# A change to a kernel

A Trainium2 kernel in Tile for eight cores. Each change is traced through the code before it is run; then its result is given, and at the end why.

## The inputs

From the reference program:

~~~python
D_MODEL = 1024
BATCH = 1
SEQ = 256
DEPTH = 2
CTX_LEN = 256
GRID_W = 64
N_DIFF_HEADS = 4
DIFF_HEAD_DIM = 64
DIFF_V_DIM = 2 * DIFF_HEAD_DIM
DIFF_WIDTH = N_DIFF_HEADS * DIFF_V_DIM
ROPE_FREQS = DIFF_HEAD_DIM // 4
ROPE_THETA = 10000.0
Q_BLOCK = 128
POOL_WINDOWS = (2, 4, 8, 16)
N_POOL_GROUPS = len(POOL_WINDOWS)
POOL_GROUP_DIM = D_MODEL // 8
POOL_WIDTH = N_POOL_GROUPS * POOL_GROUP_DIM
MIX_WIDTH = DIFF_WIDTH + POOL_WIDTH
MIX_IN_WIDTH = 3 * DIFF_WIDTH + POOL_WIDTH
CONV_WIDTH = 31
CONV_CH = D_MODEL
D_FF = 2816
N_MOD = 9
N_EVEN = (DEPTH + 1) // 2
N_ODD = DEPTH // 2
ALPHA = (2.0 * DEPTH) ** 0.25
BETA = (8.0 * DEPTH) ** -0.25
FFN_HALF = 0.5
LN_EPS = 1e-5
kernel_name = 'hybrid_diffattn_pool_conformer_dit'
_first_inputs = setup_float32
~~~

The reference program's inputs, by name, type and shape, before any split over the cores:

~~~text
x: bfloat16 [1, 256, 1024]
c: bfloat16 [1, 1024]
ctx: bfloat16 [1, 256, 1024]
c_ctx: bfloat16 [1024]
w_ada: bfloat16 [2, 1024, 9216]
b_ada: bfloat16 [2, 9216]
ln_g: bfloat16 [2, 3, 1024]
ln_b: bfloat16 [2, 3, 1024]
w_ffn_in: bfloat16 [2, 2, 1024, 5632]
w_ffn_out: bfloat16 [2, 2, 2816, 1024]
w_mix_in: bfloat16 [1, 1024, 2048]
w_mix_out: bfloat16 [1, 1024, 1024]
lam_q1: bfloat16 [1, 64]
lam_k1: bfloat16 [1, 64]
lam_q2: bfloat16 [1, 64]
lam_k2: bfloat16 [1, 64]
subln_g: bfloat16 [1, 128]
w_pool: bfloat16 [1, 4, 128, 128]
pool_scale: bfloat16 [1, 512]
w_c1: bfloat16 [1, 1024, 2048]
b_c1: bfloat16 [1, 2048]
w_dw: bfloat16 [1, 31, 1024]
b_dw: bfloat16 [1, 1024]
conv_ln_g: bfloat16 [1, 1024]
conv_ln_b: bfloat16 [1, 1024]
w_c2: bfloat16 [1, 1024, 1024]
b_c2: bfloat16 [1, 1024]
~~~

## The kernel

This version passes the check below. Parts that the changes do not touch are left out, as marked.

~~~python
import math
from contextlib import ExitStack
import ml_dtypes
import numpy as np
import concourse.bass as bass
from concourse import mybir
F32 = mybir.dt.float32
I32 = mybir.dt.int32
BF = mybir.dt.bfloat16
ALU = mybir.AluOpType
AF = mybir.ActivationFunctionType
AX = mybir.AxisListType
# ... lines 13 to 19 left out
def _rope_tables():
# ... lines 21 to 24 left out
    axis, pair, f = (p // 32) % 2, (p // 16) % 2, p % 16
# ... lines 26 to 30 left out
def _pool_bands():
    out = np.zeros((8, 2, 128, 128), np.float32)
    for r in range(8):
        win, half = (2, 4, 8, 16)[r % 4], r // 4
# ... lines 35 to 42 left out
def kernel(tc, ins, outs):
# ... lines 44 to 48 left out
    c_rope = nc.inline_tensor(np.concatenate([cosT, sinT], 1), name="c_rope")
# ... lines 50 to 52 left out
    with ExitStack() as es:
        sb = es.enter_context(tc.sbuf_pool(name="sb", bufs=1))
        wk = es.enter_context(tc.sbuf_pool(name="wk", bufs=2))
        pm = es.enter_context(tc.psum_pool(name="pm", bufs=3))
        py = es.enter_context(tc.psum_pool(name="py", bufs=2))
        pz = es.enter_context(tc.psum_pool(name="pz", bufs=2))
        pst = es.enter_context(tc.psum_pool(name="pst", bufs=1))
        def T(shape, dt, name):
            return sb.tile(shape, dt, name=name)
        def PS(shape, dt=F32, name="mm"):
            return pm.tile(shape, dt, name=name, tag="mm")
# ... lines 64 to 69 left out
        V, A, PE = nc.vector, nc.scalar, nc.tensor
        m0 = T([128, 16, 2], F32, "m0")
        m1a = T([128, 24, 2], F32, "m1a")
        m1b = T([128, 32, 2], F32, "m1b")
        m2 = T([128, 72, 2], F32, "m2")
        evs = [[T([128, 9, 4, 16], BF, f"ev{i}_{h}") for h in range(2)] for i in range(4)]
        a2as = [[T([128, 8, 4, 16], BF, f"a2a{i}_{h}") for h in range(2)] for i in range(4)]
        rsr = [T([128, 8, 16], F32, f"rsr{i}") for i in range(4)]
        mixr = T([128, 8, 2, 16], BF, "mixr")
        convr = T([128, 8, 2, 16], BF, "convr")
        outr = [T([128, 4, 256], BF, f"outr{i}") for i in range(2)]
        cc = es.enter_context(tc.collective(
            replica_groups=G8,
            shared_outs=[t[:] for t in [m0, m1a, m1b, m2, mixr, convr] + rsr + outr + sum(evs + a2as, [])],
            sems=64))
        es.enter_context(tc.manual_schedule(engines={ET.PE, ET.SP, ET.DVE, ET.Activation, ET.Pool}))
        nsem = [0]
# ... lines 87 to 103 stand in the diff
            return evs[i][k // 4][:, :, k % 4, :]
        def put_shift(i, b):
            for h in range(2):
                V.tensor_copy(out=evs[i][h][:, 8], in_=bc(b[:, 4 * h:4 * h + 4], 16))
        mats = T([128, 2, 128], BF, "mats")
        stC = T([16, 128], BF, "stC")
        stG = T([32, 128], BF, "stG")
        stH = T([32, 128], BF, "stH")
        stA = T([128, 128], BF, "stA")
        stB = T([128, 128], BF, "stB")
# ... lines 114 to 116 left out
        V.memset(stB[:], 0.0)
        A.dma_start(out=mats[:], in_=c_mats[:])
        A.dma_start(out=stC[0:8, :], in_=ins["c"][:, :].rearrange("o (r f) -> (o r) f", f=128))
        A.dma_start(out=stC[8:16, :], in_=ins["c_ctx"][:].rearrange("(r f) -> r f", f=128))
        A.preload_act_table(AF.Silu)
        adA = wk.tile([128, 8, 1152], BF, name="adA", tag="ada", bufs=1)
        ad0, ad1a, ad1b = adA[:, :, 0:256], adA[:, :, 256:640], adA[:, :, 640:1152]
# ... lines 124 to 126 left out
        def ada_src(l, off, n):
            return ada[l].rearrange("(k p) n -> p k n", p=128)[:, :, bass.ds(pid * n + off, n)]
        def dma(out, in_, after=None):
            d = nc.sync.dma_start(out=out, in_=in_)
            if after is not None:
                tc.add_manual_dep(d.ins, after.ins.name,
                                  mybir.DependencyInfo(mybir.DependencyClass.Sync, mybir.DependencyReason.DATA),
                                  reason="release this group of loads")
            return d
# ... lines 136 to 143 left out
        class Ffn:
# ... lines 145 to 149 left out
            def load1(self, kk, g, after=None):
                dma(self.w1[:, kk:kk + 4, g, :], self.src[:, kk:kk + 4, g, :], after)
            def load2(self, after=None, j0=0, j1=3):
                if j0 < min(j1, 2):
                    dma(self.w2[:, j0:min(j1, 2), :], self.so[128 * j0:128 * min(j1, 2), :].rearrange("(j p) n -> p j n", p=128), after)
                    after = None
# ... lines 156 to 161 left out
        W = [Ffn(0, 0)]
        W[0].load1(0, 0)
        W[0].load1(4, 0)
        ident = mats[:, 0, :]
# ... lines 166 to 171 left out
        def warm(n):
            ps = PS([128, 512])
            for _ in range(n):
                PE.matmul(ps[:], lhsT=junk[:, 0:128], rhs=junk[:], start=True, stop=True)
# ... lines 176 to 190 left out
        for dst, src in ((stA[18:66, :], ins["ln_g"][:].rearrange("l i (k f) -> (l i k) f", f=128)),
                         (stA[66:114, :], ins["ln_b"][:].rearrange("l i (k f) -> (l i k) f", f=128)),
                         (stA[114:122, :], ins["b_c2"][0].rearrange("(k f) -> k f", f=128)),
                         (stA[122:123, :], ins["subln_g"][:])):
            A.dma_start(out=dst, in_=src)
        class ModVec:
            def __init__(self, adw, ntile, bias, dst, pool=None):
                self.adw, self.n, self.bias, self.dst = adw, ntile, bias, dst
                self.ps = (pool or pm).tile([128, ntile, 2], F32, name="mod", tag="z" if pool else "mm")
            def mm(self, lo, hi):
                for t in range(lo, hi):
                    for k in range(8):
                        PE.matmul(self.ps[:, t, :], lhsT=self.adw[:, k, t * 128:(t + 1) * 128], rhs=silc[:, :, k],
                                  start=(k == 0), stop=(k == 7))
            def send(self):
                loc = wk.tile([128, self.n, 2], F32, name="mloc", tag=f"mloc{self.n}", bufs=1)
                r = V.tensor_tensor(out=loc[:], in0=self.ps[:], in1=bc(self.bias, 2), op=ALU.add)
                allgather(self.dst[:].rearrange("p (r t) s -> p r t s", r=8), loc[:], "R p t s -> S p R t s")
                return r
        def modvec(adw, ntile, bias, dst):
            mod = ModVec(adw, ntile, bias, dst)
            mod.mm(0, ntile)
            return mod.send()
        s0 = T([128, 8, 2], F32, "s0")
        def to_T(src, a, hi=None, lo=None):
            ps = [pool.tile([128, 4, 128], BF, name="xT", tag=tag) for pool, tag in (lo or (pm, "mm"), hi or (py, "y"))]
# ... lines 217 to 219 left out
        def mod_in(xt, s):
            hm = wk.tile([128, 8, 128], BF, name="hm", tag="hm", bufs=4)
# ... lines 222 to 237 left out
        class Chunk:
            def __init__(self, rhs, w, recv, rs=None, shift=False):
                self.rhs, self.w, self.recv, self.rs, self.shift = rhs, w, recv, rs, shift
            def g_mm(self, j, gu, ks=range(8)):
                m = 96 if j == 2 else 128
                if j == 0 and gu == 0 and 0 in ks:
                    self.a = wk.tile([128, 3, 128], BF, name="act", tag="act")
                    self.ps = {}
                if gu == 0 and 0 in ks:
                    self.ps[j] = PS([128, 2, 144 if self.shift else 128])
                for k in ks:
                    PE.matmul(self.ps[j][0:m, gu, :], lhsT=self.w.w1[:, k, gu, j * 128:j * 128 + m], rhs=self.rhs(k),
                              start=(gu == 0 and k == 0), stop=(k == 7), skip_group_check=True)
            def silu(self, j):
# ... lines 252 to 258 left out
                if self.shift:
                    if j == 0:
                        self.w.bias = wk.tile([128, 3, 2], F32, name="bw", tag="bw")
                    V.tensor_copy(out=self.w.bias[0:m, j, :], in_=self.ps[j][0:m, :, 128])
                self.sc[j] = wk.tile([128, 2, 128], F32, name="sc", tag="sc", bufs=3)
                V.tensor_tensor(out=self.sc[j][0:m], in0=self.ps[j][0:m, :, 0:128], in1=bk(self.rs[0:m], 2), op=ALU.mult)
                A.activation(self.sl[j][0:m, :], self.sc[j][0:m, 0, :], AF.Silu, bias=self.w.bias[0:m, j, 0:1])
            def mul(self, j):
                m = 96 if j == 2 else 128
                if self.rs is None:
                    V.tensor_tensor(out=self.a[0:m, j, :], in0=self.sl[j][0:m, :], in1=self.ps[j][0:m, 1, :], op=ALU.mult)
                else:
                    V.scalar_tensor_tensor(out=self.a[0:m, j, :], in0=self.sc[j][0:m, 1, :], scalar=self.w.bias[0:m, j, 1:2],
                                           in1=self.sl[j][0:m, :], op0=ALU.add, op1=ALU.mult)
            def mm1x(self, j):
                for ks in (range(4), range(4, 8)):
                    for gu in range(2):
                        self.g_mm(j, gu, ks)
            def mm1(self, j, mul=True):
                self.mm1x(j)
                self.silu(j)
                if mul:
                    self.mul(j)
            def mm2(self, js, ds=range(8)):
                if 0 in js and 0 in ds:
                    self.ys = [py.tile([128, 4, 128], F32, name="y", tag="y") for _ in range(2)]
                for j in js:
                    for d in ds:
                        m = 96 if j == 2 else 128
                        self.end = PE.matmul(self.ys[d // 4][:, d % 4, :], lhsT=self.w.w2[0:m, j, d * 128:(d + 1) * 128], rhs=self.a[0:m, j, :],
                                             start=(j == 0 and d % 4 == 0), stop=(j == 2), skip_group_check=True)
            def send(self, mid=None):
                s = sem()
                inc = 0
                for hh in range(2):
                    if hh == 1 and mid is not None:
                        mid()
# ... lines 296 to 302 stand in the diff
                    for r in range(8):
                        PE.matmul(self.zt[:, 4 * h:4 * h + 4, :].rearrange("p k t -> p (k t)"), lhsT=ident,
                                  rhs=self.recv[h][:, r].rearrange("p k t -> p (k t)"), start=(r == 0), stop=(r == 7))
            def fold_vec(self, g, hres, hook=None):
                self.ln = Norm(self.zt[:], 16, g, hres, hook)
        class Norm:
            rs_op = [None]
            def __init__(self, y, n, g=None, hres=None, hook=None):
                self.n = n
                self.zbq = wk.tile([128, 8, 2, n], BF, name="zbq", tag=f"zbq{n}")
# ... lines 313 to 327 left out
            def stats(self):
                n = self.n
                self.st = pst.tile([128, 2, n], F32, name="st", tag="st")
                for k in range(8):
                    PE.matmul(self.st[:].rearrange("p i t -> p (i t)"), lhsT=ones[:], rhs=self.zbq[:, k].rearrange("p i t -> p (i t)"),
                              start=(k == 0), stop=(k == 7))
# ... lines 334 to 362 left out
            def out(self, o, b, then=(None, None)):
                hs = (slice(0, 4), slice(4, 8))
                for h in hs:
                    V.tensor_tensor(out=self.zg[:, h], in0=self.zg[:, h], in1=bk(self.rs, 4), op=ALU.mult)
                if self.last is not None:
                    self.last()
                for h, f in zip(hs, then):
                    self.done = V.tensor_tensor(out=o[:, h], in0=self.zg[:, h], in1=bc(b[:, h], self.n), op=ALU.add)
                    if f is not None:
                        f()
# ... lines 373 to 377 left out
            def send_early(self, gb, ev, rsd, hooks=()):
                hooks = dict(hooks)
                run = lambda k: hooks[k]() if k in hooks else None
                hm = wk.tile([128, 8, self.n], BF, name="hmo", tag=f"hmo{self.n}")
                self.center()
                gain = lambda h: V.tensor_tensor(out=hm[:, 4 * h:4 * h + 4], in0=self.zc[:, 4 * h:4 * h + 4], in1=bc(gb[0][:, 4 * h:4 * h + 4], self.n), op=ALU.mult)
                self.sub()
                self.mu()
                for h, f in enumerate((self.mu2, self.var)):
                    self.sent = gain(h)
                    allgather(ev[h][:, 0:8], hm[:, 4 * h:4 * h + 4], "R p k t -> S p R k t")
                    if h == 0:
                        run("z")
                    f()
                run("g")
                for i, _ in enumerate(rsqrt(self.rs, self.q[0], self.q[2:4])):
                    run(i)
                self.done = self.rs_op[0]
                return lambda: allgather(rsd[:], self.rs, "R p t -> S p R t")
# ... lines 397 to 404 stand in the diff
            return T([128, 8], F32, f"v8_{nv[0]}")
        xt = [to_T(xs, 0)]
        psG = PS([128, 32], BF)
        PE.transpose(psG[:], stG[:], ident[0:32, 0:32])
        vG = T([128, 5], F32, "vG")
        V.tensor_copy(out=vG[:], in_=psG[:, 0:5])
        loc = modvec(ad0, 2, vG[:, 0:2], m0)
        xt.append(to_T(xs, 1, lo=(pz, "z")))
        warm(3)
        W[0].load1(0, 1, loc)
        W[0].load1(4, 1)
        W[0].load2()
        dma(stA[123:124, :], ins["pool_scale"][:, bass.ds(hd * 128, 128)])
# ... lines 418 to 423 left out
        V.tensor_scalar(out=s0[:], in0=m0[:, 8:16, :], scalar1=1.0, scalar2=None, op0=ALU.add)
        hml, hl = [], []
# ... lines 426 to 429 left out
        latB = Chunk(lambda k: hml[1][:, k, :], W[0], a2as[1])
        for gu in range(2):
# ... lines 432 to 439 left out
        wmi = T([128, 8, 4, 128], BF, "wmi")
        srcm = ins["w_mix_in"][0].rearrange("(k p) (g n) -> p k g n", p=128, g=4)[:, :, :, bass.ds(hd * 128, 128)]
        rope = T([128, 2, 256], F32, "rope")
# ... lines 443 to 445 left out
        def mod_affine(li, shift, scale):
            g, b = vec8(), vec8()
            V.scalar_tensor_tensor(out=g[:], in0=scale, scalar=1.0, in1=lng[:, li * 8:li * 8 + 8], op0=ALU.add, op1=ALU.mult)
            V.scalar_tensor_tensor(out=b[:], in0=scale, scalar=1.0, in1=lnb[:, li * 8:li * 8 + 8], op0=ALU.add, op1=ALU.mult)
            V.tensor_tensor(out=b[:], in0=b[:], in1=shift, op=ALU.add)
            return g, b
        vA = T([128, 128], F32, "vA")
        lng, lnb = vA[:, 18:66], vA[:, 66:114]
# ... lines 454 to 476 stand in the diff
                ln.stats()
            cur.mm1x(1)
            def first():
                cur.silu(0)
                cur.silu(1)
                cur.mul(0)
                cur.mul(1)
            if ln is not None:
                cur.mm1x(2)
                then(ln, {"g": first, 0: lambda: cur.silu(2), 3: lambda: cur.mul(2)})()
                for j in range(3):
                    cur.mm2((j,))
                cur.send()
                return
            cur.silu(0)
            cur.silu(1)
            prev.fold_mm()
            prev.fold_vec(g, hres, lambda: cur.mul(0))
            cur.mul(1)
            cur.mm1x(2)
            cur.mm2((0,), range(4))
            prev.ln.stats()
            cur.silu(2)
            mid = then(prev.ln, {"z": lambda: cur.mul(2)})
            cur.mm2((0,), range(4, 8))
            cur.mm2((1,))
            cur.mm2((2,))
            cur.send(mid)
# ... lines 505 to 515 stand in the diff
            mv["g0l"] = gate(0, m1a[:, 0:8, 0], 0.5)
            mv["g0c"] = gate(1, m1a[:, 0:8, 1], 0.5)
        hmc, hc, xct = [], [], []
        flat = T([128, 4, 8, 128], BF, "flat")
        def flatten(ev, i):
            for h in range(2):
                V.tensor_copy(out=flat[:, i, 4 * h:4 * h + 4].rearrange("p k (r t) -> p k r t", r=8), in_=ev[h][:, 0:8].rearrange("p r k t -> p k r t"))
        def ctx_in(a, hi):
            t = to_T(cs, a, hi)
            hmc.append(mod_in(t, 1))
            hc.append(own_resid(t, f"hc{a}", (0,)))
            xct.append(t)
        h1 = T([128, 8, 2, 16], F32, "h1")
        def first():
            mod00()
# ... lines 531 to 548 stand in the diff
            dma(lamv[:, i, :], ins[nm][0, :].partition_broadcast(128))
        dma(stB[0:8, :], ins["conv_ln_g"][0].rearrange("(k f) -> k f", f=128))
        dma(stB[8:16, :], ins["conv_ln_b"][0].rearrange("(k f) -> k f", f=128))
        dma(stB[16:47, :], ins["w_dw"][0][:, bass.ds(pid * 128, 128)])
# ... lines 553 to 580 stand in the diff
            V.scalar_tensor_tensor(out=nlam[:], in0=lame[:, 1:2], scalar=-LAM0, in1=lame[:, 0:1], op0=ALU.add, op1=ALU.subtract)
            return nlam
        def proj(out, g, ev):
            for k in range(8):
                i = PE.matmul(out, lhsT=wmi[:, k, g, :], rhs=ek(ev, k), start=(k == 0), stop=(k == 7))
            return i
        qT = T([128, 128], BF, "qT")
        kT = T([128, 4, 128], BF, "kT")
        vs = T([128, 4, 128], BF, "vs")
        us = T([128, 2, 128], BF, "us")
        psq = pz.tile([128, 2, 128], F32, name="psq", tag="z")
        rcol = T([128, 1], F32, "rcol")
        bv = T([128, 128], F32, "bv")
        def lat_k(a):
            pk = PS([128, 128])
            proj(pk[:], 1, a)
            raw = wk.tile([128, 128], BF, name="raw", tag="raw")
            A.copy(out=raw[:], in_=pk[:])
            t1 = wk.tile([128, 128], F32, name="rt1", tag="rt1")
# ... lines 600 to 602 left out
        def rotate(raw):
            pr = PS([128, 128])
            PE.matmul(pr[:], lhsT=mats[:, 1, :], rhs=raw[:], start=True, stop=True)
            return pr
        def rope_sin(pr, sin):
            t2 = wk.tile([128, 128], F32, name="rt2", tag="rt2")
            V.tensor_tensor(out=t2[:], in0=pr[:], in1=sin, op=ALU.mult)
            return t2
        def rope_add(out, t1, t2):
            V.tensor_tensor(out=out, in0=t1[:], in1=t2[:], op=ALU.add)
        def lat_vu(a):
            pv = PS([128, 256])
            for k in range(8):
                i = PE.matmul(pv[:], lhsT=flat[:, a, k, :], rhs=wmi[:, k, 2:4, :].rearrange("p g n -> p (g n)"),
                              start=(k == 0), stop=(k == 7))
            A.copy(out=vs[:, a, :], in_=pv[:, 0:128])
            A.copy(out=us[:, a, :], in_=pv[:, 128:256])
            return i
        def ctx_k(a):
            pk = PS([128, 128])
            i = proj(pk[:], 1, a)
            A.copy(out=kT[:, a, :], in_=pk[:])
            return i
        def ctx_v3():
            pv = pz.tile([128, 128], F32, name="pv3", tag="z")
            for k in range(8):
                PE.matmul(pv[:], lhsT=flat[:, 3, k, :], rhs=wmi[:, k, 2, :], start=(k == 0), stop=(k == 7))
            V.scalar_tensor_tensor(out=vs[:, 3, :], in0=pv[:], scalar=rcol[:], in1=bv[:], op0=ALU.mult, op1=ALU.add)
        def ctx_k3():
            pk = PS([128, 144])
            for k in range(8):
                PE.matmul(pk[:], lhsT=wmi[:, k, 1, :], rhs=ekx(3, k), start=(k == 0), stop=(k == 7))
            bk3 = T([128, 1], F32, "bk3")
            V.tensor_copy(out=bk3[:], in_=pk[:, 128:129])
            kr = T([128, 128], F32, "kr")
            V.tensor_tensor(out=kr[:], in0=pk[:, 0:128], in1=rs3, op=ALU.mult)
            V.tensor_scalar(out=kT[:, 3, :], in0=kr[:], scalar1=bk3[:], scalar2=None, op0=ALU.add)
        def ctx_v(a):
            pv = pz.tile([128, 128], F32, name="pv2", tag="z")
            for k in range(8):
# ... lines 643 to 704 stand in the diff
        for tt in range(2):
# ... lines 706 to 747 stand in the diff
        A.activation(rr[:, 2:3], rr[:, 1:2], AF.Exp, scale=-0.5)
        A.preload_act_table(AF.Silu)
        on = T([128, 128], BF, "on")
        V.tensor_scalar(out=on[:], in0=o1[:], scalar1=rr[:, 2:3], scalar2=1.0 - LAM0, op0=ALU.mult, op1=ALU.mult)
        pot = PS([128, 128], BF)
        PE.transpose(pot[:], on[:], ident)
# ... lines 754 to 766 stand in the diff
            def mm(out, r, ds):
                for d in ds:
                    for k in range(8):
                        PE.matmul(out[:, d, :], lhsT=w[:, k, d * 128:(d + 1) * 128], rhs=r(k), start=(k == 0), stop=(k == 7))
            def norm(a, ps):
                lns.append(Norm(ps, 16, g5, hres[:, :, a, :]))
            def send(a):
                (nwarm[a] if callable(nwarm[a]) else lambda: warm(nwarm[a]))()
                lns[a].send_early(gb, evs[pair + a], rsr[pair + a])()
            if rhs(0, None) is not None:
                ps = pz.tile([128, 8, 32], F32, name="ysq", tag="z")
                mm(ps, lambda k: rhs(k, None), range(8))
                warm(3)
                for a in range(2):
# ... lines 781 to 790 stand in the diff
                mm(pss[1], lambda k: rhs(k, 2), range(6))
                norm(0, pss[0][:])
                lns[0].stats()
                mm(pss[1], lambda k: rhs(k, 2), range(6, 8))
                send(0)
                norm(1, pss[1][:, :, 16:32])
            return lns
        mixv = mixr[:].rearrange("p (c h) x t -> p h x c t", c=2)
        h2 = T([128, 8, 2, 16], F32, "h2")
        for i in range(2):
            V.tensor_scalar(out=lnA[:, i, :], in0=vA[:, 18 + 48 * i:66 + 48 * i], scalar1=ALPHA, scalar2=None, op0=ALU.mult)
        for a, c in enumerate((latA, latB)):
            resid(h1[:, :, a, :], c.ln, 0)
        lnm = square_mm(wmo, lambda k, a: mixv[:, k % 4, k // 4], m1b[:, 0:8, 0], h1, gb, 0, (0,))
        def chunks(w, pair, recv):
            return [Chunk(lambda k, a=a: (ek if a else ekx)(pair + a, k), w, a2as[recv + a], rsr[pair + a][:].rearrange("p r t -> p (r t)"), a == 0)
                    for a in range(2)]
        def early(gb, i):
            return lambda ln, hooks: ln.send_early(gb, evs[i], rsr[i], hooks)
        f2 = chunks(W[1], 0, 0)
        f3 = chunks(W[2], 2, 2)
# ... lines 812 to 827 stand in the diff
        W[2].load2(f2[1].sent)
        resid(h3[:, :, 0, :], f2[0].ln, 2)
        wc1 = T([128, 8, 2, 128], BF, "wc1")
        srcc = ins["w_c1"][0].rearrange("(k p) (g n) -> p k g n", p=128, g=2)[:, :, :, bass.ds(pid * 128, 128)]
        wc2 = wk.tile([128, 8, 1024], BF, name="wc2", tag="wsq", bufs=1)
        srcw = ins["w_c2"][0].rearrange("(k p) n -> p k n", p=128)
        g3 = gate(3, m2[:, 16:24, 0], 0.5)
        gb3 = mod_affine(3, m2[:, 24:32, 0], m2[:, 32:40, 0])
        put_shift(0, gb3[1])
        rslot(f3[0], f2[1], g2, h2[:, :, 1, :], early(gb2, 3))
        for g in range(2):
            dma(wc1[:, :, g, :], srcc[:, :, g, :], f3[0].sent if g == 0 else None)
        resid(h3[:, :, 1, :], f2[1].ln, 2)
# ... lines 841 to 851 left out
        def glu_mm(a):
            pa = PS([128, 2, 128 if a else 144])
            for h in range(2):
                for g in range(2):
                    for k in range(4 * h, 4 * h + 4):
                        PE.matmul(pa[:, g, :], lhsT=wc1[:, k, g, :], rhs=(ek if a else ekx)(a, k), start=(g == 0 and k == 0), stop=(k == 7),
                                  skip_group_check=True)
# ... lines 859 to 861 left out
            sc = wk.tile([128, 2, 128], F32, name="sc", tag="sc", bufs=3)
# ... lines 863 to 901 left out
        V.tensor_tensor(out=acc[0][:], in0=acc[0][:], in1=acc[1][:], op=ALU.add)
        V.tensor_scalar(out=zcv[:, 0:7, 0, :], in0=pc0[:, 0:112].rearrange("p (s t) -> p s t", t=16), scalar1=bdw, scalar2=None, op0=ALU.add)
        V.tensor_tensor(out=zcv[:, 7, 0, :], in0=pc[:, 0:16], in1=acc[0][:, 0:16], op=ALU.add)
        mk = V.tensor_tensor(out=zcv[:, :, 1, :], in0=pc[:, 16:144].rearrange("p (s t) -> p s t", t=16),
# ... lines 906 to 917 left out
        V.tensor_tensor(out=cq[:, 4:8], in0=cv[:, 4:8], in1=cv[:, 4:8], op=ALU.mult)
# ... lines 919 to 925 left out
        V.tensor_copy(out=cn[:, 3, :], in_=cst[:, 0, :])
# ... lines 927 to 931 left out
        V.tensor_tensor(out=cn[:, 2, :], in0=cn[:, 3, :], in1=cn[:, 3, :], op=ALU.mult)
        V.scalar_tensor_tensor(out=cn[:, 0, :], in0=cst[:, 1, :], scalar=EPS, in1=cn[:, 2, :], op0=ALU.add, op1=ALU.subtract)
        for i, _ in enumerate(rsqrt(cn[:, 1, :], cn[:, 0, :], (cn[:, 2, :], cn[:, 3, :]))):
            (lambda: cmul(0), lambda: None, lambda: None, lambda: None)[i]()
        cact = T([128, 2, 8, 16], BF, "cact")
        for a in range(2):
            V.tensor_tensor(out=cz[a][:], in0=cz[a][:], in1=bk(cn[:, 1, 16 * a:16 * a + 16], 8), op=ALU.mult)
            V.tensor_tensor(out=cz[a][:], in0=cz[a][:], in1=bc(vB[:, 8:16], 16), op=ALU.add)
            A.activation(cact[:, a], cz[a][:], AF.Silu)
# ... lines 941 to 943 left out
        gb = mod_affine(4, m2[:, 48:56, 0], m2[:, 56:64, 0])
        g4 = gate(4, m2[:, 64:72, 0], 0.5)
        put_shift(2, gb[1])
        h5 = T([128, 8, 2, 16], F32, "h5")
        lnc = square_mm(wc2, lambda k, a: None if a is None else cact[:, a, k, :] if a < 2 else cact[:, :, k, :], m2[:, 40:48, 0], h4b, gb, 2, (2,))
        f4 = chunks(W[3], 2, 0)
        brow = T([64, 256], BF, "brow")
        diag = T([64, 16], F32, "diag")
# ... lines 952 to 962 stand in the diff
            col = wk.tile([64, 1], F32, name="fcol", tag="fcol")
            ln.center()
            ln.mu()
            ln.sub()
            ln.mu2()
            gain = lambda i: V.tensor_tensor(out=fin[:, i], in0=ln.zc[:].rearrange("p (q i) t -> p i q t", i=2)[:, i],
                                             in1=bc(lng[:, 40:48].rearrange("p (q i) -> p i q", i=2)[:, i], 16), op=ALU.mult)
# ... lines 970 to 975 left out
            V.tensor_tensor(out=sc[:, 0:16], in0=ln.q[2][0:64, :], in1=diag[:], op=ALU.mult)
            next(steps)
            next(steps)
            V.scalar_tensor_tensor(out=sc[:, 16:32], in0=ln.q[3][0:64, :], scalar=RC, in1=sc[:, 0:16], op0=ALU.add, op1=ALU.mult, accum_out=col[:])
            return fin, col
        def emit(fc, a):
            fin, col = fc
            fsb = wk.tile([64, 256], BF, name="fsb", tag="fsb")
            pf = PS([64, 2, 128], BF)
            for i in range(2):
                PE.transpose(pf[:, i, :], fin[:, i].rearrange("p q t -> p (q t)"), ident)
            V.scalar_tensor_tensor(out=fsb[:], in0=pf[:].rearrange("p i f -> p (i f)"), scalar=col[:], in1=brow[:], op0=ALU.mult, op1=ALU.add)
# ... lines 988 to 996 stand in the diff
        def final(ln, hook):
            hook["z"]()
            fins.append(finish(ln))
        rslot(f4[1], f4[0], g4, h5[:, :, 0, :], final)
        fin0, = fins
        emit(fin0, 0)
        f4[1].fold_mm()
        f4[1].fold_vec(g4, h5[:, :, 1, :])
        f4[1].ln.stats()
        emit(finish(f4[1].ln), 1)
~~~

## The check

Each version is built for the chip and then run in the instruction-level simulator with its race detector on. The run must end, and the outputs must be finite and agree with the reference within bounds. A version can fail by a data race, a semaphore race, a deadlock, NaN or inf, wrong values, a read of memory that it has not written, or a refusal by the build. The simulator fills memory that was never written with NaN and refuses most reads of bytes that still belong to an earlier tile. Tile gives a tile its slot at its first write; tiles of one tag take their slots in the order in which the code first writes them, while other ready work may be reordered; a deadlock over slots is found when the kernel is built.

## Change 1, to the kernel above

~~~diff
--- before.py
+++ after.py
@@ -87,17 +87,14 @@
         def sem():
             nsem[0] += 1
             return cc.sems[nsem[0] - 1]
-        arrivals = []
-        def arrive(s, inc, dst):
-            arrivals.append(cc.wait_inc(s, inc, acquire=dst).ins.name)
         def allgather(dst, src, pat):
             s = sem()
             inc = cc.remote_dma_broadcast_einops(dst, src, remote_sem=s, repeat=pat)
-            arrive(s, inc, [dst])
+            cc.wait_inc(s, inc, acquire=[dst])
         def alltoall(dst, src, pat):
             s = sem()
             inc = cc.remote_dma_broadcast_einops(dst, src, remote_sem=s, rearrange=pat)
-            arrive(s, inc, [dst])
+            cc.wait_inc(s, inc, acquire=[dst])
         def ek(i, k):
             return evs[i][k // 4][:, 0:8, k % 4, :]
         def ekx(i, k):
@@ -296,7 +293,7 @@
                     part = wk.tile([128, 8, 4, 16], BF, name="part", tag=f"part{hh}")
                     self.sent = A.copy(out=part[:], in_=self.ys[hh][:].rearrange("p k (s t) -> p s k t", s=8))
                     inc += cc.remote_dma_broadcast_einops(self.recv[hh][:], part[:], remote_sem=s, rearrange="R p S k t -> S p R k t")
-                arrive(s, inc, [t[:] for t in self.recv])
+                cc.wait_inc(s, inc, acquire=[t[:] for t in self.recv])
             def fold_mm(self):
                 self.zt = pz.tile([128, 8, 16], F32, name="z", tag="z")
                 for h in range(2):
@@ -397,8 +394,13 @@
             def send(self, gb, ev, hooks=()):
                 hm = wk.tile([128, 8, self.n], BF, name="hmo", tag=f"hmo{self.n}")
                 self.norm(gb[0][:], hooks)
-                self.out(hm[:], gb[1][:], [
-                    lambda h=h: allgather(ev[h][:, 0:8], hm[:, 4 * h:4 * h + 4, :], "R p k t -> S p R k t") for h in range(2)])
+                self.out(hm[:], gb[1][:])
+                def go():
+                    s, inc = sem(), 0
+                    for h in range(2):
+                        inc += cc.remote_dma_broadcast_einops(ev[h][:, 0:8], hm[:, 4 * h:4 * h + 4, :], remote_sem=s, repeat="R p k t -> S p R k t")
+                    cc.wait_inc(s, inc, acquire=[ev[h][:, 0:8] for h in range(2)])
+                return go
         nv = [0]
         def vec8():
             nv[0] += 1
@@ -454,23 +456,31 @@
         lnA = T([128, 2, 48], F32, "lnA")
         def resid(out, ln, li, eng=V):
             ln.again(out, lnA[:, 0, li * 8:li * 8 + 8], lnA[:, 1, li * 8:li * 8 + 8], eng)
-        def slot(cur, prev, g, hres, gb, ev, early=(), nwarm=0):
-            for j in range(2):
-                cur.mm1(j, j == 0)
-                if len(early) > j:
-                    early[j]()
+        def slot(cur, prev, g, hres, gb, ev, early=()):
+            cur.mm1(0)
+            for gu in range(2):
+                cur.g_mm(1, gu, range(4))
+            if early:
+                early[0]()
+            for gu in range(2):
+                cur.g_mm(1, gu, range(4, 8))
+            cur.silu(1)
+            for f in early[1:]:
+                f()
             prev.fold_mm()
             prev.fold_vec(g() if callable(g) else g, hres, lambda: cur.mul(1))
             if xct:
                 own_resid(xct.pop(), None, (1,), hc[-1])
-            cur.mm1(2, False)
+            cur.mm1x(2)
+            cur.mm2((0,), range(4))
             prev.ln.stats()
-            prev.ln.send(gb() if callable(gb) else gb, ev, {0: lambda: cur.mul(2)})
-            cur.mm2((0, 1))
+            cur.silu(2)
+            go = prev.ln.send(gb() if callable(gb) else gb, ev, {0: lambda: cur.mul(2)})
+            cur.mm2((0,), range(4, 8))
+            cur.mm2((1,))
             cur.mm2((2,))
             cur.send()
-            if nwarm:
-                warm(nwarm)
+            go()
         def rslot(cur, prev=None, g=None, hres=None, then=None, ln=None, stats=True):
             cur.mm1x(0)
             if ln is not None and stats:
@@ -505,11 +515,13 @@
         mv = {}
         vH = T([128, 13], F32, "vH")
         def mod00():
-            mv["loc"] = modvec(ad1a, 3, vG[:, 2:5], m1a)
-            psA = PS([128, 128], BF)
+            mod = ModVec(ad1a, 3, vG[:, 2:5], m1a, pz)
+            mod.mm(0, 3)
+            mv["loc"] = mod.send()
+            psA = pst.tile([128, 128], BF, name="psA", tag="st")
             PE.transpose(psA[:], stA[:], ident)
             V.tensor_copy(out=vA[:], in_=psA[:])
-            psH = PS([128, 32], BF)
+            psH = py.tile([128, 32], BF, name="psH", tag="y")
             PE.transpose(psH[:], stH[:], ident[0:32, 0:32])
             V.tensor_copy(out=vH[:], in_=psH[:, 0:13])
         def mod0():
@@ -531,18 +543,20 @@
             for kk in range(0, 8, 4):
                 dma(ad1b[:, kk:kk + 4, :], ada_src(0, 5120, 512)[:, kk:kk + 4], mv["loc"] if kk == 0 else None)
             dma(wmi[:, :, 1, :], srcm[:, :, 1, :])
-            dma(wmi[:, :, 0, :], srcm[:, :, 0, :])
-            ctx_in(0, (pz, "z"))
         def gbl0():
             mv["gbl"] = mod_affine(0, m1a[:, 8:16, 0], m1a[:, 16:24, 0])
             return mv["gbl"]
         slot(latB, latA, lambda: mv["g0l"], hl[0][:], gbl0, evs[0],
-             early=(first, mod0))
+             early=(first, lambda: ctx_in(0, (pz, "z")), mod0))
         g0l, g0c, gbl = (mv[n] for n in ("g0l", "g0c", "gbl"))
         gbc = mod_affine(0, m1a[:, 8:16, 1], m1a[:, 16:24, 1])
-        for g in (2, 3):
-            dma(wmi[:, :, g, :], srcm[:, :, g, :], latB.sent if g == 2 else None)
-        dma(rope[:], c_rope[:, :].rearrange("p (a t) -> p a t", a=2))
+        for g in (0, 2, 3):
+            dma(wmi[:, :, g, :], srcm[:, :, g, :], latB.sent if g == 0 else None)
+        ctxA = Chunk(lambda k: hmc[0][:, k, :], W[0], a2as[2])
+        ctxB = Chunk(lambda k: hmc[1][:, k, :], W[0], a2as[3])
+        slot(ctxA, latB, g0l, hl[1][:], gbl, evs[1],
+             early=(lambda: None, lambda: ctx_in(1, (pz, "z"))))
+        dma(rope[:], c_rope[:, :].rearrange("p (a t) -> p a t", a=2), ctxA.sent)
         dma(band[:], c_band[bass.ds(pid, 1)].rearrange("o a p t -> p (o a) t"))
         dma(wpl[:], ins["w_pool"][0, bass.ds(hd, 1)].rearrange("o c d -> (o c) d"))
         for i, nm in enumerate(("lam_q1", "lam_k1", "lam_q2", "lam_k2")):
@@ -553,28 +567,20 @@
         dma(stB[56:57, :], ins["b_c1"][:, bass.ds(pid * 128, 128)])
         dma(stB[57:58, :], ins["b_c1"][:, bass.ds(pid * 128 + 1024, 128)])
         dma(stB[58:59, :], ins["b_dw"][:, bass.ds(pid * 128, 128)])
-        ctxA = Chunk(lambda k: hmc[0][:, k, :], W[0], a2as[2])
-        ctxB = Chunk(lambda k: hmc[1][:, k, :], W[0], a2as[3])
-        slot(ctxA, latB, g0l, hl[1][:], gbl, evs[1],
-             early=(lambda: ctx_in(1, (pz, "z")),))
         W.append(Ffn(0, 1))
-        W[1].load1(0, 0, ctxA.sent)
+        W[1].load1(0, 0)
         for kk, gu in ((4, 0), (0, 1), (4, 1)):
             W[1].load1(kk, gu)
         modvec(ad1b, 4, vH[:, 0:4], m1b)
         slot(ctxB, ctxA, g0c, hc[0][:], gbc, evs[2])
-        psB = PS([128, 64], BF)
-        PE.transpose(psB[:], stB[0:64, :], ident[0:64, 0:64])
         vB = T([128, 64], F32, "vB")
-        V.tensor_copy(out=vB[:], in_=psB[:])
         dwt = wk.tile([128, 31, 128], BF, name="dwt", tag="big8", bufs=1)
         def dwt_part(lo, hi):
             for t in range(lo, hi):
                 nc.gpsimd.tensor_scalar(out=dwt[:, t, :], in0=ident, scalar1=vB[:, 16 + t:17 + t], scalar2=None, op0=ALU.mult)
-        dwt_part(0, 9)
         wmo = wk.tile([128, 8, 1024], BF, name="wmo", tag="wsq", bufs=1)
         srco = ins["w_mix_out"][0].rearrange("(k p) n -> p k n", p=128)
-        for k0, k1 in ((0, 2), (2, 4), (4, 5)):
+        for k0, k1 in ((0, 2), (2, 3)):
             dma(wmo[:, k0:k1], srco[:, k0:k1], ctxB.sent if k0 == 0 else None)
         def lam1(lame):
             nlam = T([128, 1], F32, "nlam")
@@ -643,62 +649,75 @@
                 PE.matmul(pv[:], lhsT=flat[:, a, k, :], rhs=wmi[:, k, 2, :], start=(k == 0), stop=(k == 7))
             (A.copy if a == 2 else V.tensor_copy)(out=vs[:, a, :], in_=pv[:])
         ad2 = wk.tile([128, 8, 1152], BF, name="ad2", tag="ada", bufs=1)
-        flatten(evs[0], 0)
-        flatten(evs[1], 1)
         half = pidv // 4
         qsrc = psq[:, bass.ds(half, 1), :].rearrange("p o t -> p (o t)")
+        psB = PS([128, 64], BF)
+        PE.transpose(psB[:], stB[0:64, :], ident[0:64, 0:64])
+        V.tensor_copy(out=vB[:], in_=psB[:])
+        dwt_part(0, 22)
         raw0, t10, pk0 = lat_k(0)
         rope_cos(t10, pk0, 0)
         proj(psq[:, 0, :], 0, 0)
+        flatten(evs[0], 0)
         raw1, t11, pk1 = lat_k(1)
+        A.preload_act_table_set("natural_log_exp_and_others")
         pr = rotate(raw0)
         rope_add(kT[:, 0, :], t10, rope_sin(pr, rope[:, 1, 0:128]))
         rope_cos(t11, pk1, 1)
         proj(psq[:, 1, :], 0, 1)
         pr = rotate(raw1)
-        rope_add(kT[:, 1, :], t11, rope_sin(pr, rope[:, 1, 128:256]))
-        lat_vu(0)
-        ctxB.fold_mm()
-        flatten(evs[2], 2)
+        bb = T([128, 8], BF, "bb")
+        V.tensor_copy(out=bb[:], in_=gbc[1][:])
         lamt = T([128, 64], F32, "lamt")
         lams = T([128, 2], F32, "lams")
         for i in range(2):
             V.scalar_tensor_tensor(out=lamt[:], in0=lamv[:, 2 * i, :], scalar=1.0, in1=lamv[:, 2 * i + 1, :], op0=ALU.mult, op1=ALU.mult,
                                    accum_out=lams[:, i:i + 1])
-        bb = T([128, 8], BF, "bb")
-        V.tensor_copy(out=bb[:], in_=gbc[1][:])
-        qraw = wk.tile([128, 128], BF, name="raw", tag="qraw")
-        t1q = wk.tile([128, 128], F32, name="rt1", tag="rt1q")
-        ctxB.fold_vec(g0c, hc[1][:])
-        V.tensor_copy(out=qraw[:], in_=qsrc)
-        V.tensor_tensor(out=t1q[:], in0=qsrc, in1=rope[:, 0, bass.ds(half * 128, 128)], op=ALU.mult)
-        ctxB.ln.stats()
-        A.preload_act_table_set("natural_log_exp_and_others")
+        rope_add(kT[:, 1, :], t11, rope_sin(pr, rope[:, 1, 128:256]))
         lame = T([128, 2], F32, "lame")
         A.activation(lame[:], lams[:], AF.Exp)
-        ctx_k(2)
-        lat_vu(1)
-        pr = rotate(qraw)
         pb = PS([128, 128])
         for k in range(8):
             PE.matmul(pb[:], lhsT=bb[:, k:k + 1].to_broadcast([128, 128]), rhs=wmi[:, k, 2, :], start=(k == 0), stop=(k == 7))
         A.copy(out=bv[:], in_=pb[:])
+        qraw = wk.tile([128, 128], BF, name="raw", tag="qraw")
+        t1q = wk.tile([128, 128], F32, name="rt1", tag="rt1q")
+        V.tensor_copy(out=qraw[:], in_=qsrc)
+        V.tensor_tensor(out=t1q[:], in0=qsrc, in1=rope[:, 0, bass.ds(half * 128, 128)], op=ALU.mult)
         put_shift(3, gbc[1])
+        nlam = lam1(lame)
+        ctxB.fold_mm()
+        ctxB.fold_vec(g0c, hc[1][:])
+        lat_vu(0)
+        pr = rotate(qraw)
+        flatten(evs[1], 1)
+        rope_add(qT[:], t1q, rope_sin(pr, rope[:, 1, bass.ds(half * 128, 128)]))
+        ctxB.ln.stats()
+        ctx_k(2)
+        for h in range(2):
+            A.copy(out=flat[:, 2, 4 * h:4 * h + 4].rearrange("p k (r t) -> p k r t", r=8), in_=evs[2][h][:, 0:8].rearrange("p r k t -> p k r t"))
+        lat_vu(1)
         ctxB.ln.send_early(gbc, evs[3], rsr[3])()
         rs3 = rsr[3][:].rearrange("p r t -> p (r t)")
-        dwt_part(9, 22)
-        dma(wmo[:, 5:8], srco[:, 5:8], ctxB.ln.done)
-        def ada2(c0, c1):
-            return ada_src(1, 0, 1152)[:, :, c0:c1]
-        for c0, c1 in ((0, 256), (256, 704)):
-            dma(ad2[:, :, c0:c1], ada2(c0, c1))
+        dma(wmo[:, 3:6], srco[:, 3:6], ctxB.ln.done)
+        dma(wmo[:, 6:8], srco[:, 6:8])
+        def ada2(t0, t1):
+            return dict(out=ad2[:, :, 128 * t0:128 * t1], in_=ada_src(1, 0, 1152)[:, :, 128 * t0:128 * t1])
+        dma(**ada2(0, 3))
         W.append(Ffn(1, 0))
-        rope_add(qT[:], t1q, rope_sin(pr, rope[:, 1, bass.ds(half * 128, 128)]))
-        sc = [py.tile([128, 4, 128], F32, name="sc", tag="y") for _ in range(2)]
-        sm = T([128, 14], F32, "sm")
+        sca = [py.tile([128, 384], F32, name="sc", tag="y") for _ in range(2)]
+        mx = T([128, 2, 2], F32, "mx")
+        nm = T([128, 2, 2], F32, "nm")
+        la = T([128, 8, 2], F32, "la")
         pex = T([128, 2, 512], BF, "pex")
-        for h in range(2):
-            A.copy(out=flat[:, 3, 4 * h:4 * h + 4].rearrange("p k (r t) -> p k r t", r=8), in_=evs[3][h][:, 0:8].rearrange("p r k t -> p k r t"))
+        pT = T([128, 2, 4, 128], BF, "pT")
+        heads = range(2)
+        for m in heads:
+            PE.matmul(sca[m][:], lhsT=qT[m * 64:(m + 1) * 64, :], rhs=kT[m * 64:(m + 1) * 64, 0:3, :].rearrange("p a t -> p (a t)"), start=True, stop=True)
+        for m in heads:
+            V.tensor_reduce(out=mx[:, 0, m:m + 1], in_=sca[m][:], axis=AX.X, op=ALU.max)
+            V.tensor_scalar(out=nm[:, 0, m:m + 1], in0=mx[:, 0, m:m + 1], scalar1=-0.125, scalar2=None, op0=ALU.mult)
+            A.activation(pex[:, m, 0:384], sca[m][:], AF.Exp, bias=nm[:, 0, m:m + 1], scale=0.125, accum_out=la[:, 0, m:m + 1])
         ctx_k3()
         ctx_v(2)
         pp = PS([128, 128])
@@ -706,42 +725,55 @@
             PE.matmul(pp[:], lhsT=us[:, tt, :], rhs=band[:, tt, :], start=(tt == 0), stop=(tt == 1))
         pld = T([128, 128], BF, "pld")
         A.copy(out=pld[:], in_=pp[:])
-        pp2 = PS([128, 128])
+        def turn(m):
+            ps = PS([128, 3, 128], BF)
+            for kt in range(3):
+                PE.transpose(ps[:, kt, :], pex[:, m, kt * 128:(kt + 1) * 128], ident)
+            return ps
+        flatten(evs[3], 3)
+        ppt0 = turn(0)
+        A.copy(out=pT[:, 0, 0:3], in_=ppt0[:])
+        scb = PS([128, 2, 128])
+        for m in heads:
+            PE.matmul(scb[:, m, :], lhsT=qT[m * 64:(m + 1) * 64, :], rhs=kT[m * 64:(m + 1) * 64, 3, :], start=(m == 0), stop=True, skip_group_check=True)
+        ppt1 = turn(1)
+        V.tensor_reduce(out=mx[:, 1, :], in_=scb[:], axis=AX.X, op=ALU.max)
+        V.scalar_tensor_tensor(out=nm[:, 1, :], in0=mx[:, 1, :], scalar=-0.125, in1=nm[:, 0, :], op0=ALU.mult, op1=ALU.min)
+        for m in heads:
+            A.activation(pex[:, m, 384:512], scb[:, m, :], AF.Exp, bias=nm[:, 1, m:m + 1], scale=0.125, accum_out=la[:, 1, m:m + 1])
+        V.tensor_tensor(out=la[:, 2, :], in0=nm[:, 1, :], in1=nm[:, 0, :], op=ALU.subtract)
+        fa = la[:, 3, :]
+        A.activation(fa, la[:, 2, :], AF.Exp)
+        V.tensor_copy(out=pT[:, 1, 0:3], in_=ppt1[:])
         rj = T([128, 128], F32, "rj")
         V.scalar_tensor_tensor(out=rj[:], in0=rs3, scalar=1.0, in1=ident, op0=ALU.mult, op1=ALU.mult, accum_out=rcol[:])
-        for m in range(2):
-            PE.matmul(sc[m][:], lhsT=qT[m * 64:(m + 1) * 64, :], rhs=kT[m * 64:(m + 1) * 64, :, :], start=True, stop=True)
-        for m in range(2):
-            x = sc[m][:].rearrange("p a t -> p (a t)")
-            V.tensor_reduce(out=sm[:, m:m + 1], in_=x, axis=AX.X, op=ALU.max)
-            V.tensor_scalar(out=sm[:, 6 + m:7 + m], in0=sm[:, m:m + 1], scalar1=-0.125, scalar2=None, op0=ALU.mult)
-            A.activation(pex[:, m, :], x, AF.Exp, bias=sm[:, 6 + m:7 + m], scale=0.125, accum_out=sm[:, 8 + m:9 + m])
+        ctx_v3()
+        pp2 = PS([128, 128])
         PE.matmul(pp2[:], lhsT=wpl[:], rhs=pld[:], start=True, stop=True)
-        ctx_v3()
-        warm(2)
-        nlam = lam1(lame)
+        poa, pob = (pz.tile([128, 2, 128], F32, name="po", tag="z") for _ in range(2))
+        for m in heads:
+            for kt in range(3):
+                PE.matmul(poa[:, m, :], lhsT=pT[:, m, kt, :], rhs=vs[:, kt, :], start=(m == 0 and kt == 0), stop=(kt == 2), skip_group_check=True)
+        pptb = PS([128, 2, 128], BF)
+        for m in heads:
+            PE.transpose(pptb[:, m, :], pex[:, m, 384:512], ident)
+        V.tensor_copy(out=pT[:, :, 3, :], in_=pptb[:])
+        for m in heads:
+            PE.matmul(pob[:, m, :], lhsT=pT[:, m, 3, :], rhs=vs[:, 3, :], start=(m == 0), stop=True, skip_group_check=True)
+        V.tensor_tensor(out=la[:, 4, :], in0=la[:, 0, :], in1=fa, op=ALU.mult)
+        V.tensor_tensor(out=la[:, 5, :], in0=la[:, 4, :], in1=la[:, 1, :], op=ALU.add)
+        V.reciprocal(out=la[:, 6, :], in_=la[:, 5, :])
         mixs = T([128, 8, 2, 16], BF, "mixs")
-        mixp = lambda: V.tensor_scalar(out=mixs[:, :, 1, :], in0=pp2[:].rearrange("p (s t) -> p s t", s=8),
-                        scalar1=vA[:, 123:124], scalar2=None, op0=ALU.mult)
-        pT = T([128, 2, 4, 128], BF, "pT")
-        po = [pz.tile([128, 128], F32, name="po", tag="z") for _ in range(2)]
-        rl = sm[:, 10:12]
-        for m in range(2):
-            ppt = PS([128, 4, 128], BF)
-            for kt in range(4):
-                PE.transpose(ppt[:, kt, :], pex[:, m, kt * 128:(kt + 1) * 128], ident)
-            V.tensor_copy(out=pT[:, m], in_=ppt[:])
-            V.reciprocal(out=sm[:, 10 + m:11 + m], in_=sm[:, 8 + m:9 + m])
-            if m == 1:
-                V.tensor_tensor(out=sm[:, 11:12], in0=sm[:, 11:12], in1=nlam[:], op=ALU.mult)
-        mixp()
-        for m in range(2):
-            for kt in range(4):
-                PE.matmul(po[m][:], lhsT=pT[:, m, kt, :], rhs=vs[:, kt, :], start=(kt == 0), stop=(kt == 3))
+        V.tensor_scalar(out=mixs[:, :, 1, :], in0=pp2[:].rearrange("p (s t) -> p s t", s=8), scalar1=vA[:, 123:124], scalar2=None, op0=ALU.mult)
+        V.tensor_tensor(out=la[:, 6, 1:2], in0=la[:, 6, 1:2], in1=nlam[:], op=ALU.mult)
+        V.tensor_tensor(out=la[:, 7, :], in0=la[:, 6, :], in1=fa, op=ALU.mult)
         o0 = T([128, 128], F32, "o0")
         o1 = T([128, 128], F32, "o1")
-        V.tensor_scalar(out=o0[:], in0=po[0][:], scalar1=sm[:, 10:11], scalar2=None, op0=ALU.mult)
-        V.scalar_tensor_tensor(out=o1[:], in0=po[1][:], scalar=sm[:, 11:12], in1=o0[:], op0=ALU.mult, op1=ALU.add)
+        V.tensor_scalar(out=o0[:], in0=poa[:, 0, :], scalar1=la[:, 7, 0:1], scalar2=None, op0=ALU.mult)
+        for po, i, m in ((poa, 7, 1), (pob, 6, 0), (pob, 6, 1)):
+            V.scalar_tensor_tensor(out=o1[:], in0=po[:, m, :], scalar=la[:, i, m:m + 1], in1=o0[:], op0=ALU.mult, op1=ALU.add)
+            o0, o1 = o1, o0
+        o0, o1 = o1, o0
         rr = T([128, 4], F32, "rr")
         V.scalar_tensor_tensor(out=o0[:], in0=o1[:], scalar=1.0 / 128.0, in1=o1[:], op0=ALU.mult, op1=ALU.mult, accum_out=rr[:, 0:1])
         A.activation(rr[:, 1:2], rr[:, 0:1], AF.Ln, bias=epsT[:])
@@ -754,13 +786,13 @@
         mk = V.tensor_scalar(out=mixs[:, :, 0, :], in0=pot[:].rearrange("p (s t) -> p s t", s=8),
                         scalar1=vA[:, 122:123], scalar2=None, op0=ALU.mult)
         alltoall(mixr[:], mixs[:], "R p S c t -> S p R c t")
-        dma(ad2[:, :, 704:1152], ada2(704, 1152), mk)
+        dma(**ada2(3, 7), after=mk)
         W[1].load2(None, 0, 1)
         gb = mod_affine(1, m1b[:, 8:16, 0], m1b[:, 16:24, 0])
         g2 = gate(2, m1b[:, 24:32, 0], 0.5)
         put_shift(0, gb[1])
         mod2 = ModVec(ad2, 9, vH[:, 4:13], m2, pz)
-        mod2.mm(0, 5)
+        mod2.mm(0, 3)
         dwt_part(22, 31)
         def square_mm(w, rhs, g5, hres, gb, pair, nwarm):
             lns = []
@@ -781,10 +813,9 @@
                     norm(a, ps[:, :, 16 * a:16 * a + 16])
                 lns[0].stats()
                 send(0)
-                mod2.mm(5, 9)
                 warm(1)
                 lns[1].stats()
-                warm(1)
+                mod2.mm(3, 7)
             else:
                 pss = [pz.tile([128, 8, n], F32, name="ysq", tag="z") for n in (16, 32)]
                 mm(pss[0], lambda k: rhs(k, 0), range(8))
@@ -812,16 +843,18 @@
         def f2a(ln, hooks):
             r = early(gb, 1)(ln, hooks)
             W[1].load2(ln.sent, 1, 3)
+            dma(**ada2(7, 9))
             W[2].load1(0, 0)
-            W[2].load1(4, 0)
-            mod2.send()
             return r
         rslot(f2[0], then=f2a, ln=lnm[1], stats=False)
+        mod2.mm(7, 9)
+        mod2.send()
         for a in range(2):
             resid(h2[:, :, a, :], lnm[a], 1)
         gb2 = mod_affine(2, m2[:, 0:8, 0], m2[:, 8:16, 0])
         put_shift(2, gb2[1])
-        W[2].load1(0, 1, f2[0].sent)
+        W[2].load1(4, 0, f2[0].sent)
+        W[2].load1(0, 1)
         W[2].load1(4, 1)
         h3 = T([128, 8, 2, 16], F32, "h3")
         rslot(f2[1], f2[0], g2, h2[:, :, 0, :], early(gb2, 2))
@@ -952,11 +985,7 @@
         V.tensor_reduce(out=diag[:], in_=ident[0:64, 0:64].rearrange("p (q t) -> p t q", q=4), axis=AX.X, op=ALU.max)
         rslot(f4[0], then=early(gb, 3), ln=lnc[1])
         for q in range(4):
-            d = dma(brow[16 * q:16 * q + 16, :], ins["ln_b"][1, 2, 256 * q:256 * q + 256].partition_broadcast(16))
-            if q == 0:
-                for name in arrivals:
-                    tc.add_manual_dep(d.ins, name, mybir.DependencyInfo(mybir.DependencyClass.Sync, mybir.DependencyReason.DATA),
-                                      reason="arrivals so far")
+            dma(brow[16 * q:16 * q + 16, :], ins["ln_b"][1, 2, 256 * q:256 * q + 256].partition_broadcast(16))
         def finish(ln):
             fin = wk.tile([128, 2, 4, 16], BF, name="fin", tag="fin")
             sc = wk.tile([64, 32], F32, name="fsc", tag="fsc")
@@ -988,9 +1017,8 @@
             s, inc = sem(), 0
             for q in range(4):
                 inc += cc.remote_dma_broadcast_einops(outr[a][:, q, :], fsb[16 * q:16 * q + 16, :], remote_sem=s, repeat="R p c -> S (R p) c")
-            arrive(s, inc, [outr[a][:]])
-            for eng, q in ((nc.sync, 0), (nc.scalar, 2)):
-                eng.dma_start(out=outs[0][0, a * 128:(a + 1) * 128, 256 * q:256 * q + 512], in_=outr[a][:, q:q + 2, :].rearrange("p q c -> p (q c)"))
+            cc.wait_inc(s, inc, acquire=[outr[a][:]])
+            nc.sync.dma_start(out=outs[0][0, a * 128:(a + 1) * 128, :], in_=outr[a][:].rearrange("p q c -> p (q c)"))
         for a in range(2):
             resid(h5[:, :, a, :], lnc[a], 4)
         fins = []
~~~

### Trace

1. Hunks in order.
 - `arrive`/`arrivals` become plain `cc.wait_inc(..., acquire=...)` in `allgather`, `alltoall`, `Chunk.send`.
 - `Norm.send` returns `go`: two broadcasts on one semaphore, one wait (`ev`, `hm`).
 - `slot`: chunk j=1 is split around `early[0]`, `mm2((0,))` is split at d=4, `go()` is last (tags `mm`, `y`, `z`, `st`).
 - `mod00`: its PSUM tiles go to `pz`/`pst`/`py`.
 - Loads of `wmi`, `rope`, `W[1]`, `wmo`, `ad2` are regrouped; `ctx_in(0)` is now an early hook.
 - `psB`/`vB`/`dwt_part` move later.
 - Attention: keys 0:384 into `sca` (tag `y`), keys 384:512 into `scb` (tag `mm`), merged through `la`, `poa`, `pob` (tag `z`).
 - `mod2` runs as 0:3, 3:7, 7:9.
 - The `brow` dependencies on arrivals go; the output store becomes one DMA.

2. Semaphores. In `go`, `s, inc = sem(), 0`, then `inc +=` twice and one `wait_inc(s, inc, ...)` acquiring both halves. Could a partial count release a reader? The wait is on the sum, on a fresh index of `cc.sems`, as in `Chunk.send`. One wait replaces two, so fewer of the 64 semaphores are used. The readers of `evs`, such as `flatten` and `ek`, follow the acquire. This closes.

3. Removed `brow` dependencies. Does any read lose its order? `brow` is written from `ins` and read in `emit`; received tiles are guarded by their own `acquire`. Nothing printed reads a received tile through `brow`. For reuse across cores, `evs[0]` is rewritten by pair 0's `send_early`. That follows the mix `alltoall`, which every core joins after its `lat_k`, `proj`, `flatten` and `flatten(evs[3], 3)`. This closes on printed lines.

4. `slot`, j=1. `g_mm(1, 0, range(4))` allocates `ps[1]` and starts at k=0; `g_mm(1, 1, range(4))` has start False over cleared bits; `range(4, 8)` continues to stop at k=7. Does `early[0]` clear that bank? In `first`, `ModVec(..., pz)`, `psA` (pst) and `psH` (py) take other banks. `ctx_in` uses one `mm` tile (three slots) and one `z`. `ps[1]` is released by `mul(1)`, the hook in `fold_vec`; between them only one further `mm` tile is seen. No cycle.

5. `mm2((0,), range(4))` allocates both `ys`; d=0 starts `ys[0]`. `range(4, 8)` does not contain 0, so nothing is reallocated, and d=4 starts `ys[1]`. `mul(2)` runs as hook 0 of `send`, before `mm2((2,))`, and `silu(2)` precedes it. Correct.

6. Loads. `wmo` is covered by (0,2), (2,3), (3,6), (6,8). `wmi` g=1 is loaded in `first`, g=0,2,3 after `latB.sent`. `ad2` is covered by tiles 0:3, 3:7 and 7:9. `mod2.mm(0,3)`, `(3,7)`, `(7,9)` each come after their DMA is issued in the text. `mod2` holds one `z` slot until `mod2.send()`, and `ysq` holds the other; the next fold comes after that send. `vB` is written from `psB` before `dwt_part(0, 22)`. These close.

7. `lat_k` and the q path. `psq` is in `z`; both `proj` groups run one after the other, and `qsrc` is read before `ctxB.fold_mm`. `nlam = lam1(lame)` follows the `Exp`. `put_shift(3)` writes column 8, while the gather writes 0:8. `rs3` is defined before `ctx_k3`. These close.

8. `mm` slots in attention: `pk` of `ctx_k3`, `pp`, `ppt0`, then `scb`, `ppt1`, `pp2`, `pptb`. `scb` needs `pk` read by VectorE (`bk3`, `kr`), which precedes the reduce of `scb` in program order. `ppt1` needs the `pld` copy; `pp2` needs the ScalarE copy of `ppt0`; `pptb` needs the two Exp reads of `scb`. `pot` needs the copy of `ppt1`. All are issued earlier, so no deadlock. `z`: `pv2`, `pv3`, `poa`, `pob` recycle in the same way.

9. Softmax arithmetic. `nm[:,1] = min(-0.125*mx1, nm0)`; `fa = exp(nm1 - nm0)`; the denominator is `la0*fa + la1`; `la7 = la6*fa` scales `poa`, and `la6` scales `pob`. `nlam` enters `la6[:,1]` before `la7`. Swaps with buffers A, B: B = poa1 term + A, A = pob0 term + B, B = pob1 term + A; after the final swap `o1` is B. Right.

10. PSUM flags. `poa` starts only at m=0, kt=0; the m=1 columns find clear bits and are overwritten. All its operands span 128 partitions, so there is one row tile. `pob` is the same.

11. The score matmuls use 64-row operands. For `sca`, m=0 takes `qT[0:64]` and m=1 takes `qT[64:128]`: different row tiles of the array. Each m writes its own `sca[m]`, 384 fp32 = 1536 B in its own bank. No conflict.

12. For `scb`, the lines are
 `scb = PS([128, 2, 128])`
 `PE.matmul(scb[:, m, :], lhsT=qT[m * 64:(m + 1) * 64, :], rhs=kT[m * 64:(m + 1) * 64, 3, :], start=(m == 0), ...)`.
 `scb` is 2*128*4 = 1024 B, so it is one bank. m=0 writes columns 0:128 from rows 0–63; m=1 writes columns 128:256 from rows 64–127, over all 128 partitions. Does anything keep the two apart? They are neighbours on the TensorE queue with no instruction between them; the transposes of `ppt1` come after. m=1 needs only `qT` and `kT`, which are ready whenever m=0's are.

13. Is queue order enough? The Trainium skill's PSUM page says that different row tiles may not access one bank at the same time, that software must prevent it, and that two such writes to one bank and quadrant raise a collision from 4 fp32 columns up. Its TensorE page says that matmuls in distinct row groups run concurrently, starting about 4 ns apart. At 128 columns each, the two streams overlap. Disjoint columns do not help, since the conflict is by bank and quadrant. Ordinary same-engine order does not wait for completion here, and no semaphore stands between the two. The replaced code put each head in its own `sc[m]`.

14. Other operands of fewer than 128 rows: the `psB` transpose (rows 0–63, one instruction) and `mm2` with m=96 (rows 0–95, overlapping the previous matmul's rows). `pptb`'s transposes use 128 rows. Only `scb` has the hazard.

15. Weighing. Semaphores, slots, coverage and arithmetic close. The one fault found is the pair of `scb` writes from row tiles 0 and 64 into one bank with nothing ordering them; their adjacency makes it independent of the schedule. The forecast is a PSUM bank conflict between these two matmuls; the remaining doubt is whether the detector models row tiles.

Verdict before the run: it fails with a data race (chance of passing: 32 in 100).

### Result

The version failed with a data race.

~~~text
concourse.bass_interp.WorkerRaceCondition: Worker process crashed during simulation: 1 (exit code 1), 5 (exit code 1), 8 (exit code 1)
Worker 1 raised bass_rust.PsumBankConflict: PSUM bank conflict (core 0): PE WRITE(mm_1255) and the earlier PE WRITE(mm_1255) both use PSUM bank 0, partitions 0-31, and nothing orders them: the earlier instruction is PE instruction #1190 and engine PE is only synchronized with PE instructions through #1182. PSUM collision: two Tensor Engine matmuls from different row tiles (stationary operands at SBUF partitions 0 and 64, tiling mode 64x128) write the same PSUM bank quadrant (partitions 0-127 and 0-127) without ordering. The PE array runs different row tiles of one tiling mode concurrently; on  [cut]
Prior Instruction I-1256 :  PE Matmult wait:S[Activation_88]>=56 out=[dt.float32@mm_1255_set:[[256, 128], [1, 128]]] in=[dt.bfloat16@kT_992_set+384:[[512, 64], [1, 128]], dt.bfloat16@qT_991_set:[[128, 64], [1, 128]]] start_tensor_calc=True stop_tensor_calc=True tile_size=(64, 128) tile_position=(0, 0) ldweights=False  layer=timed_kernel
Current Instruction I-1257 :  PE Matmult out=[dt.float32@mm_1255_set+128:[[256, 128], [1, 128]]] in=[dt.bfloat16@kT_992_set+33152:[[512, 64], [1, 128]], dt.bfloat16@qT_991_set+8192:[[128, 64], [1, 128]]] start_tensor_calc=False stop_tensor_calc=True tile_size=(64, 128) tile_position=(64, 0) ldweights=False  update:S[PE_88]+=2 layer=timed_kernel
Prior Instruction Traceback:
File "kernel.py", line 738, in kernel
PE.matmul(scb[:, m, :], lhsT=qT[m * 64:(m + 1) * 64, :], rhs=kT[m * 64:(m + 1) * 64, 3, :], start=(m == 0), stop=True, skip_group_check=True)
~~~

## Why change 1 failed

Another version passed the same check. Against the failing version:

~~~diff
--- before.py
+++ after.py
@@ -733,14 +733,15 @@
         flatten(evs[3], 3)
         ppt0 = turn(0)
         A.copy(out=pT[:, 0, 0:3], in_=ppt0[:])
-        scb = PS([128, 2, 128])
+        scb = [pool.tile([128, 128], F32, name="scb", tag=tag) for pool, tag in ((pm, "mm"), (pst, "st"))]
         for m in heads:
-            PE.matmul(scb[:, m, :], lhsT=qT[m * 64:(m + 1) * 64, :], rhs=kT[m * 64:(m + 1) * 64, 3, :], start=(m == 0), stop=True, skip_group_check=True)
+            PE.matmul(scb[m][:], lhsT=qT[m * 64:(m + 1) * 64, :], rhs=kT[m * 64:(m + 1) * 64, 3, :], start=True, stop=True)
         ppt1 = turn(1)
-        V.tensor_reduce(out=mx[:, 1, :], in_=scb[:], axis=AX.X, op=ALU.max)
+        for m in heads:
+            V.tensor_reduce(out=mx[:, 1, m:m + 1], in_=scb[m][:], axis=AX.X, op=ALU.max)
         V.scalar_tensor_tensor(out=nm[:, 1, :], in0=mx[:, 1, :], scalar=-0.125, in1=nm[:, 0, :], op0=ALU.mult, op1=ALU.min)
         for m in heads:
-            A.activation(pex[:, m, 384:512], scb[:, m, :], AF.Exp, bias=nm[:, 1, m:m + 1], scale=0.125, accum_out=la[:, 1, m:m + 1])
+            A.activation(pex[:, m, 384:512], scb[m][:], AF.Exp, bias=nm[:, 1, m:m + 1], scale=0.125, accum_out=la[:, 1, m:m + 1])
         V.tensor_tensor(out=la[:, 2, :], in0=nm[:, 1, :], in1=nm[:, 0, :], op=ALU.subtract)
         fa = la[:, 3, :]
         A.activation(fa, la[:, 2, :], AF.Exp)
~~~

The fault is the pair of score matmuls `PE.matmul(scb[:, m, :], lhsT=qT[m * 64:(m + 1) * 64, :], ...)` into one tile, `scb = PS([128, 2, 128])`. That tile takes 1024 bytes per partition, so both heads share one 2 KiB bank. Head 0 uses rows 0–63 and head 1 rows 64–127: the message prints `tile_position=(0, 0)` and `(64, 0)`, both in PSUM bank 0 and all 128 partitions. I-1257 carries no wait, and PE is synchronized with its own work only through #1182, while the earlier write is #1190.

The deciding rule is on the Trainium skill's PSUM page and in the message: different row tiles of one tiling mode may not write one bank quadrant at the same time, and software must order them. Disjoint columns do not help. The kernel before the change gave each head its own tile, `sc[m]`.

The repair gives each head its own `scb` tile, one in `pm` and one in `pst`, with `scb[m][:]` in the matmul, the reduce and the `Exp`. The banks then differ, which cures the fault rather than hiding it.

A chip would be harmed too: the PSUM page reports error 1004 for such writes from 4 fp32 columns per matmul, and these have 128.

The trace in hindsight. The forecast was right. Steps 12 and 13 decided it: one bank, row tiles 0 and 64, nothing between them. Recounted, 2*128*4 = 1024 bytes and 384*4 = 1536 bytes hold. Step 14's list of narrow operands is incomplete: it leaves out the 16-row transpose of `stC` and the 32-row transposes of `stG` and `stH`. Each is one write into a tile of its own, so `scb` stays the only hazard. Step 11 correctly set `sca` apart, with one tile per head. The message settles step 15's doubt whether the detector models row tiles: it names them. Step 4's "only one further `mm` tile is seen" rested partly on left-out lines of `to_T` and `mod_in`, and step 3 on printed lines only; the passing version, which keeps both changes, shows no fault there in the simulator.

To carry over. When a change packs the outputs of matmuls of one tiling mode whose stationary operands start at different partitions, such as 0 and 64, into one PSUM tile, check that they do not share a bank quadrant without a wait or an explicit drain between them; disjoint columns and queue order do not protect them.
